# Phase 1 re-timing: input DMA cuts, PLE transpose and matmul order, input-norm work shared between ScalarE and VectorE, key/value weight split placement

A Trainium2 kernel in Tile, reviewed for correctness before it was run.

## The reference

~~~python
import math
import jax, jax.numpy as jnp
from jax import lax
import numpy as np
D_MODEL = 1024
BATCH = 1
SEQ = 512
DEPTH = 1
HEAD_DIM = 64
D_MIX = D_MODEL
SWA_WIDTH = D_MIX // 2
MOBA_WIDTH = D_MIX - SWA_WIDTH
SWA_Q_HEADS = SWA_WIDTH // HEAD_DIM
SWA_KV_HEADS = 2
SWA_KV_WIDTH = SWA_KV_HEADS * HEAD_DIM
MOBA_HEADS = MOBA_WIDTH // HEAD_DIM
N_HEADS_TOTAL = SWA_Q_HEADS + MOBA_HEADS
WINDOW = 128
SWA_BLOCK = 128
MOBA_BLOCK = 256
MOBA_TOPK = 3
MOBA_QCHUNK = 32
NUM_BUCKETS = 32
MAX_DISTANCE = 1024
PLE_DIM = 256
RMS_EPS = 1e-6
IN_SPLITS = (SWA_WIDTH, SWA_KV_WIDTH, SWA_KV_WIDTH, SWA_WIDTH,
             MOBA_WIDTH, MOBA_WIDTH, MOBA_WIDTH, MOBA_WIDTH)
IN_COLS = sum(IN_SPLITS)
kernel_name = "hybrid_swa_sink_moba_t5bias_ple"
def rms_norm(x, g):
    xf = x.astype(jnp.float32)
    r = lax.rsqrt(jnp.mean(xf * xf, axis=-1, keepdims=True) + RMS_EPS)
    return (xf * r).astype(x.dtype) * g
def rel_bucket(dist):
    n = jnp.maximum(dist, 0)
    max_exact = NUM_BUCKETS // 2
    nf = jnp.maximum(n, 1).astype(jnp.float32)
    large = max_exact + (jnp.log(nf / max_exact) / math.log(MAX_DISTANCE / max_exact)
                         * (NUM_BUCKETS - max_exact)).astype(jnp.int32)
    large = jnp.minimum(large, NUM_BUCKETS - 1)
    return jnp.where(n < max_exact, n, large)
def swa_attention(q, k, v, sinks, bias_table):
    B, S, Hq, Dh = q.shape
    Hkv = k.shape[2]
    G = Hq // Hkv
    blk = SWA_BLOCK
    nb = S // blk
    qb = q.reshape(B, nb, blk, Hkv, G, Dh)
    pad = ((0, 0), (blk, 0), (0, 0), (0, 0))
    kb = jnp.pad(k, pad).reshape(B, nb + 1, blk, Hkv, Dh)
    vb = jnp.pad(v, pad).reshape(B, nb + 1, blk, Hkv, Dh)
    kband = jnp.concatenate([kb[:, :-1], kb[:, 1:]], axis=2)
    vband = jnp.concatenate([vb[:, :-1], vb[:, 1:]], axis=2)
    logits = jnp.einsum('bnqhgd,bnkhd->bnhgqk', qb, kband).astype(jnp.float32) * (Dh ** -0.5)
    qi = jnp.arange(blk, dtype=jnp.int32)[:, None]
    kj = jnp.arange(2 * blk, dtype=jnp.int32)[None, :]
    dist = qi + blk - kj
    bias = bias_table[rel_bucket(dist)].astype(jnp.float32)
    bias = bias.reshape(blk, 2 * blk, Hkv, G).transpose(2, 3, 0, 1)
    kpos = jnp.arange(nb, dtype=jnp.int32)[:, None] * blk - blk + kj
    valid = ((dist >= 0) & (dist < WINDOW))[None] & (kpos >= 0)[:, None, :]
    logits = jnp.where(valid[None, :, None, None], logits + bias, -jnp.inf)
    sink = sinks.astype(jnp.float32).reshape(Hkv, G)[None, None, :, :, None, None]
    m = jnp.maximum(jnp.max(logits, axis=-1, keepdims=True), sink)
    e = jnp.exp(logits - m)
    probs = e / (jnp.sum(e, axis=-1, keepdims=True) + jnp.exp(sink - m))
    out = jnp.einsum('bnhgqk,bnkhd->bnqhgd', probs.astype(v.dtype), vband)
    return out.reshape(B, S, Hq * Dh)
def moba_attention(q, k, v, bias_table):
    B, S, H, Dh = q.shape
    BS = MOBA_BLOCK
    nblk = -(-S // BS)
    Sp = nblk * BS
    pad = ((0, 0), (0, Sp - S), (0, 0), (0, 0))
    q, k, v = jnp.pad(q, pad), jnp.pad(k, pad), jnp.pad(v, pad)
    kblocks = k.reshape(B, nblk, BS, H, Dh)
    vblocks = v.reshape(B, nblk, BS, H, Dh)
    kmean = jnp.mean(kblocks.astype(jnp.float32), axis=2)
    scores = jnp.einsum('bshd,bnhd->bshn', q.astype(jnp.float32), kmean)
    qblk = jnp.arange(Sp, dtype=jnp.int32) // BS
    past = jnp.arange(nblk, dtype=jnp.int32)[None, :] < qblk[:, None]
    scores = jnp.where(past[None, :, None, :], scores, -jnp.inf)
    k_sel = max(1, min(MOBA_TOPK, nblk))
    _, idx = lax.top_k(scores, k_sel)
    valid = idx < qblk[None, :, None, None]
    kbh = kblocks.transpose(0, 3, 1, 2, 4)
    vbh = vblocks.transpose(0, 3, 1, 2, 4)
    QC = MOBA_QCHUNK
    nch = Sp // QC
    q_c = q.reshape(B, nch, QC, H, Dh).transpose(1, 0, 2, 3, 4)
    idx_c = idx.reshape(B, nch, QC, H, k_sel).transpose(1, 0, 2, 3, 4)
    valid_c = valid.reshape(B, nch, QC, H, k_sel).transpose(1, 0, 2, 3, 4)
    bi = jnp.arange(B)[:, None, None, None]
    hi = jnp.arange(H)[None, None, :, None]
    hi5 = jnp.arange(H)[None, None, :, None, None]
    key_off = jnp.arange(BS, dtype=jnp.int32)
    scale = Dh ** -0.5
    def chunk_fn(args):
        qc, idxc, validc, c = args
        ksel = kbh[bi, hi, idxc]
        vsel = vbh[bi, hi, idxc]
        qpos = c * QC + jnp.arange(QC, dtype=jnp.int32)
        logit_sel = jnp.einsum('bqhd,bqhskd->bqhsk', qc, ksel).astype(jnp.float32) * scale
        kpos_sel = idxc[..., None] * BS + key_off
        dist_sel = qpos[None, :, None, None, None] - kpos_sel
        bias_sel = bias_table[rel_bucket(dist_sel), hi5].astype(jnp.float32)
        logit_sel = jnp.where(validc[..., None], logit_sel + bias_sel, -jnp.inf)
        own = (c * QC) // BS
        kown = lax.dynamic_slice_in_dim(k, own * BS, BS, axis=1)
        vown = lax.dynamic_slice_in_dim(v, own * BS, BS, axis=1)
        logit_own = jnp.einsum('bqhd,bkhd->bqhk', qc, kown).astype(jnp.float32) * scale
        dist_own = qpos[:, None] - (own * BS + key_off)[None, :]
        bias_own = bias_table[rel_bucket(dist_own)].astype(jnp.float32).transpose(0, 2, 1)
        logit_own = jnp.where((dist_own >= 0)[None, :, None, :], logit_own + bias_own[None], -jnp.inf)
        logits = jnp.concatenate([logit_sel.reshape(B, QC, H, k_sel * BS), logit_own], axis=-1)
        probs = jax.nn.softmax(logits, axis=-1).astype(v.dtype)
        p_sel = probs[..., :k_sel * BS].reshape(B, QC, H, k_sel, BS)
        p_own = probs[..., k_sel * BS:]
        return (jnp.einsum('bqhsk,bqhskd->bqhd', p_sel, vsel)
                + jnp.einsum('bqhk,bkhd->bqhd', p_own, vown))
    out = lax.map(chunk_fn, (q_c, idx_c, valid_c, jnp.arange(nch, dtype=jnp.int32)))
    out = out.transpose(1, 0, 2, 3, 4).reshape(B, Sp, H * Dh)
    return out[:, :S]
def hybrid_layer(x, p_i, norm_g, w_in, sinks, rel_bias, w_out, ple_g, w_ple_gate, w_ple_proj):
    B, S, _ = x.shape
    h = rms_norm(x, norm_g)
    proj = h @ w_in
    offs = np.cumsum(IN_SPLITS)[:-1].tolist()
    a_q, a_k, a_v, a_g, b_q, b_k, b_v, b_g = jnp.split(proj, offs, axis=-1)
    a_out = swa_attention(a_q.reshape(B, S, SWA_Q_HEADS, HEAD_DIM),
                          a_k.reshape(B, S, SWA_KV_HEADS, HEAD_DIM),
                          a_v.reshape(B, S, SWA_KV_HEADS, HEAD_DIM),
                          sinks, rel_bias[:, :SWA_Q_HEADS])
    b_out = moba_attention(b_q.reshape(B, S, MOBA_HEADS, HEAD_DIM),
                           b_k.reshape(B, S, MOBA_HEADS, HEAD_DIM),
                           b_v.reshape(B, S, MOBA_HEADS, HEAD_DIM),
                           rel_bias[:, SWA_Q_HEADS:])
    mixed = jnp.concatenate([a_out * jax.nn.silu(a_g), b_out * jax.nn.silu(b_g)], axis=-1)
    x = x + mixed @ w_out
    gate = jax.nn.sigmoid(rms_norm(x, ple_g) @ w_ple_gate)
    return x + (p_i @ w_ple_proj) * gate
def setup_inputs(seed: int = 0) -> dict:
    key = jax.random.key(seed)
    ks = jax.random.split(key, 12)
    f32 = jnp.float32
    return {
        "x": jax.random.normal(ks[0], (BATCH, SEQ, D_MODEL), f32),
        "p": jax.random.normal(ks[1], (DEPTH, BATCH, SEQ, PLE_DIM), f32),
        "norm_in": 1.0 + 0.02 * jax.random.normal(ks[2], (DEPTH, D_MODEL), f32),
        "w_in": jax.random.normal(ks[3], (DEPTH, D_MODEL, IN_COLS), f32) * D_MODEL ** -0.5,
        "sinks": 0.5 * jax.random.normal(ks[4], (DEPTH, SWA_Q_HEADS), f32),
        "rel_bias": 0.5 * jax.random.normal(ks[5], (NUM_BUCKETS, N_HEADS_TOTAL), f32),
        "w_out": jax.random.normal(ks[6], (DEPTH, D_MIX, D_MODEL), f32) * D_MIX ** -0.5,
        "ple_norm": 1.0 + 0.02 * jax.random.normal(ks[7], (DEPTH, D_MODEL), f32),
        "w_ple_gate": jax.random.normal(ks[8], (DEPTH, D_MODEL, D_MODEL), f32) * D_MODEL ** -0.5,
        "w_ple_proj": jax.random.normal(ks[9], (DEPTH, PLE_DIM, D_MODEL), f32) * (0.5 * PLE_DIM ** -0.5),
        "final_norm": 1.0 + 0.02 * jax.random.normal(ks[10], (D_MODEL,), f32),
    }
def reference(x, p, norm_in, w_in, sinks, rel_bias, w_out, ple_norm, w_ple_gate, w_ple_proj, final_norm):
    for i in range(DEPTH):
        x = hybrid_layer(x, p[i], norm_in[i], w_in[i], sinks[i], rel_bias, w_out[i],
                         ple_norm[i], w_ple_gate[i], w_ple_proj[i])
    return rms_norm(x, final_norm)
_drawn_inputs = setup_inputs
def setup_inputs(seed=0):
    import zlib
    import numpy as np
    out = dict(_drawn_inputs(seed))
    spreads = {}
    factors = {'norm_in': 8.0,
     'sinks': 54.619,
     'ple_norm': 64.0,
     'final_norm': 8.539,
     'p': 7.411,
     'w_ple_gate': 8.0,
     'w_ple_proj': 7.444}
    for name, (base, spread) in spreads.items():
        noise = np.random.default_rng([zlib.crc32(name.encode()), seed]).standard_normal(out[name].shape)
        drawn = base * np.exp(spread * noise) if base else spread * noise
        out[name] = __import__('jax').numpy.asarray(drawn.astype(out[name].dtype))
    for name, factor in factors.items():
        out[name] = (out[name] * factor).astype(out[name].dtype)
    return out
~~~

## The kernel before

This version passed the check below.

~~~python
import math
from collections import deque
from contextlib import ExitStack
import concourse.bass as bass
import concourse.tile as tile
from concourse import mybir
from concourse.masks import make_identity
from concourse._compat import with_exitstack
F32 = mybir.dt.float32
BF16 = mybir.dt.bfloat16
F32R = mybir.dt.float32r
AF = mybir.ActivationFunctionType
ALU = mybir.AluOpType
P = 128
SEQ = 512
D = 1024
NT = SEQ // P
KC = D // P
DH = 64
HA = 8
HB = 8
NBUCK = 32
PLE = 256
EPS = 1e-6
RD = D ** -0.5
SCALE = DH ** -0.5
NEG = -1.0e30
JB = 640
JA = 384
JT = JB + JA
MANUAL = {mybir.EngineType.PE, mybir.EngineType.SP}
C_AQ, C_AK, C_AG, C_BQ, C_BK, C_BV, C_BG = 0, 512, 768, 1280, 1792, 2304, 2816
@with_exitstack
def hybrid_layer_kernel(
    ctx: ExitStack,
    tc: tile.TileContext,
    x: bass.AP,
    p: bass.AP,
    norm_in: bass.AP,
    w_in: bass.AP,
    sinks: bass.AP,
    rel_bias: bass.AP,
    w_out: bass.AP,
    ple_norm: bass.AP,
    w_ple_gate: bass.AP,
    w_ple_proj: bass.AP,
    final_norm: bass.AP,
    onehot: bass.AP,
    out: bass.AP,
):
    nc = tc.nc
    x2d = x.rearrange("b (t p) d -> (b t) p d", p=P)
    p2d = p.rearrange("l b (t p) d -> (l b t) p d", p=P)
    o2d = out.rearrange("b (t p) d -> (b t) p d", p=P)
    wi = w_in.rearrange("l (k p) c -> p (l k) c", p=P)
    wo = w_out.rearrange("l (k p) c -> p (l k) c", p=P)
    wg = w_ple_gate.rearrange("l (k p) c -> p (l k) c", p=P)
    wp = w_ple_proj.rearrange("l (k p) c -> p (l k) c", p=P)
    def bcast(ap, n):
        return bass.AP(tensor=ap.tensor, offset=ap.offset, ap=[[0, P], [1, n]])
    PS = bass.MemoryType.PSUM
    cpool = ctx.enter_context(tc.tile_pool(name="cpool", bufs=1))
    wraw = ctx.enter_context(tc.tile_pool(name="wraw", bufs=2))
    whl = ctx.enter_context(tc.tile_pool(name="whl", bufs=2))
    hpool = ctx.enter_context(tc.tile_pool(name="hpool", bufs=1))
    small = ctx.enter_context(tc.tile_pool(name="small", bufs=5))
    dram = ctx.enter_context(tc.tile_pool(name="dram", bufs=1, space=bass.MemoryType.DRAM))
    psum = ctx.enter_context(tc.tile_pool(name="psum", bufs=2, space=PS))
    ctx.enter_context(tc.manual_schedule(engines=MANUAL))
    def bank(shape, name, tag):
        return psum.tile(shape, F32, name=name, tag=tag)
    def tok(t):
        return slice(t * P, (t + 1) * P)
    class Weights:
        def __init__(self, name, srcs, a=KC, pool=None, cuts=4, engines="AD"):
            self.name, self.srcs, self.a, self.cuts, self.engines = name, srcs, a, cuts, engines
            self.pool = pool or whl
            self.done, self.raw, self.flat = 0, None, None
        def load(self):
            if self.raw is not None:
                return
            self.raw = wraw.tile([P, 2048], F32, name="raw_" + self.name, tag="raw")
            v = self.raw.rearrange("p (a b) -> p a b", a=self.a)
            o = 0
            for s in self.srcs:
                nc.sync.dma_start(v[:, :, o:o + s.shape[2]], s)
                o += s.shape[2]
        def split(self):
            self.load()
            if self.flat is None:
                hi = self.pool.tile([P, 2048], F32R, name="hi_" + self.name, tag="whi")
                lo = self.pool.tile([P, 2048], F32R, name="lo_" + self.name, tag="wlo")
                self.flat = hi, lo
                self.hi = hi.rearrange("p (a b) -> p a b", a=self.a)
                self.lo = lo.rearrange("p (a b) -> p a b", a=self.a)
            if self.done == self.cuts:
                return
            hi, lo = self.flat
            w = 2048 // self.cuts
            sl = slice(self.done * w, (self.done + 1) * w)
            nc.scalar.activation(hi[:, sl], self.raw[:, sl], AF.Copy)
            e = nc.gpsimd if self.engines[1] == "P" and self.done % 2 else nc.vector
            e.tensor_sub(lo[:, sl], self.raw[:, sl], hi[:, sl].bitcast(F32))
            self.done += 1
        def finish(self):
            while self.done < self.cuts:
                self.split()
    def add_part(r, part):
        s = small.tile([P, 1], F32, name="rs")
        nc.gpsimd.tensor_add(s, epst if r is None else r, part)
        return s
    def rstd(r):
        s = small.tile([P, 1], F32, name="rs3")
        nc.gpsimd.tensor_tensor(s, r, mhalf, op=ALU.pow)
        return s
    def three(acc, sh, sl, mh, ml, first, last):
        nc.tensor.matmul(acc, sh, mh, start=first, stop=False)
        nc.tensor.matmul(acc, sh, ml, start=False, stop=False)
        nc.tensor.matmul(acc, sl, mh, start=False, stop=last)
    def split_T(hi, lo, src):
        nc.scalar.activation(hi, src, AF.Copy)
        nc.vector.tensor_sub(lo, src, hi.bitcast(F32))
    ident = cpool.tile([P, P], F32, name="ident")
    rev = cpool.tile([P, P], F32, name="rev")
    mhalf = cpool.tile([P, 1], F32, name="mhalf")
    epst = cpool.tile([P, 1], F32, name="epst")
    nsink = cpool.tile([P, HA], F32, name="nsink")
    cpool.tile([P, 8], F32, name="pad_c")
    small.tile([P, 16], F32, name="pad_s", bufs=1)
    d_tab = dram.tile([HA + HB, JT], F32, name="d_tab")
    acts = hpool.tile([P, KC, 2, SEQ], F32R, name="acts")
    ple = hpool.tile([P, NT, D], F32, name="ple")
    def chunk(name, cols, **kw):
        return Weights(name, [wi[:, :, c:c + n] for c, n in cols], **kw)
    w_akv = chunk("akv", [(C_AK, 256)])
    w_qg = [chunk(f"aqg{c}", [(C_AQ + c * P, P), (C_AG + c * P, P)]) for c in range(4)]
    w_bv = [chunk(f"bv{n}", [(C_BV + n * 256, 256)]) for n in range(2)]
    w_bkq = [chunk(f"bkq{n}", [(C_BK + n * P, P), (C_BQ + n * P, P)]) for n in range(4)]
    w_bg = [chunk(f"bg{n}", [(C_BG + n * 256, 256)]) for n in range(2)]
    def wide(src, n, name, pool=None):
        ns = slice(n * 512, (n + 1) * 512)
        return [Weights(f"{name}{n}{a}", [src[:, a * 4:(a + 1) * 4, ns]], a=4, pool=pool) for a in range(2)]
    with ExitStack() as ph1:
        ph1.enter_context(tc.manual_schedule())
        xp = ph1.enter_context(tc.tile_pool(name="xp", bufs=2))
        cp1 = ph1.enter_context(tc.tile_pool(name="cp1", bufs=1))
        p_sb = cp1.tile([P, NT, PLE], F32, name="p_sb")
        pv = p.rearrange("l b (t p) d -> p (l b t) d", p=P)
        wraw_p = cp1.tile([P, 2, 2, 512], F32, name="wraw_p")
        g_rows = cp1.tile([KC, P], F32, name="g_rows")
        nc.sync.dma_start(p_sb[:, 0:1], pv[:, 0:1])
        nc.sync.dma_start(wraw_p[:, 0, 0], wp[:, 0, 0:512])
        nc.sync.dma_start(p_sb[:, 1:4], pv[:, 1:4])
        nc.sync.dma_start(wraw_p[:, 0, 1], wp[:, 1, 0:512])
        warm = cp1.tile([P, P], BF16, name="warm")
        nc.vector.memset(warm, 0.0)
        first = cp1.tile([P, 56], F32, name="first")
        nc.scalar.activation(first[:, 0:1], warm[:, 0:1], AF.Copy)
        accw = bank([P, 512], "accw", "o")
        def warm_up(n):
            for _ in range(n):
                nc.tensor.matmul(accw[:, 0:P], warm[:, 0:P], warm, start=True, stop=True)
        warm_up(21)
        g_col = cp1.tile([P, KC], F32, name="g_col")
        x_sb = [xp.tile([P, D], F32, name="x_t", bufs=NT) for t in range(NT)]
        nc.sync.dma_start(x_sb[0], x2d[0])
        nc.sync.dma_start(g_rows, norm_in.rearrange("l (k c) -> (l k) c", c=P))
        nc.sync.dma_start(wraw_p[:, 1], wp[:, :, 512:1024])
        for t in range(1, NT):
            nc.sync.dma_start(x_sb[t], x2d[t])
        w_akv.load()
        relx = cp1.tile([DH, P], F32, name="relx")
        oh = cp1.tile([P, JT], F32, name="oh")
        nc.gpsimd.memset(relx, 0.0)
        nc.gpsimd.memset(relx[NBUCK:NBUCK + 1, 0:HA + HB], NEG)
        nc.sync.dma_start(relx[0:NBUCK, 0:HA + HB], rel_bias)
        nc.sync.dma_start(oh, onehot)
        nc.sync.dma_start(nsink, bcast(sinks, HA))
        w_qg[0].load()
        make_identity(nc, ident)
        nc.gpsimd.memset(mhalf, -0.5)
        nc.gpsimd.memset(epst, EPS)
        nc.gpsimd.memset(rev, 0.0)
        nc.gpsimd.affine_select(out=rev, in_=rev, pattern=[[1, P]], compare_op=ALU.not_equal, fill=1.0,
                                base=1 - P, channel_multiplier=1)
        def bias_tables():
            relr = cp1.tile([P, P], F32R, name="relr")
            ohr = cp1.tile([P, JT], F32R, name="ohr")
            tab = cp1.tile([HA + HB, JT], F32, name="tab")
            nc.gpsimd.tensor_scalar_mul(nsink, nsink, -1.0)
            nc.scalar.activation(relr[0:DH, :], relx, AF.Copy)
            nc.vector.tensor_sub(relr[DH:P, :], relx, relr[0:DH, :].bitcast(F32))
            nc.gpsimd.tensor_copy(ohr, oh)
            def mm():
                for n in range(2):
                    acc = bank([P, 512], "acc_tab", "o")
                    ns = slice(n * 512, (n + 1) * 512)
                    nc.tensor.matmul(acc, relr, ohr[:, ns], start=True, stop=True)
                    nc.scalar.activation(tab[:, ns], acc[0:HA + HB, :], AF.Copy)
                nc.sync.dma_start(d_tab, tab)
            return mm
        wph = whl.tile([P, 2, 2, 512], F32R, name="wph", tag="whi")
        wpl = whl.tile([P, 2, 2, 512], F32R, name="wpl", tag="wlo")
        pTh = cp1.tile([P, 2, SEQ], F32R, name="pTh")
        pTl = cp1.tile([P, 2, SEQ], F32R, name="pTl")
        def p_trans(t):
            tp = bank([P, 2, P], "tp", "tp")
            for k in range(2):
                nc.tensor.transpose(tp[:, k, :], p_sb[:, t, k * P:(k + 1) * P], ident)
            nc.scalar.activation(pTh[:, :, tok(t)], tp, AF.Copy)
            return lambda: nc.vector.tensor_sub(pTl[:, :, tok(t)], tp, pTh[:, :, tok(t)].bitcast(F32))
        rx = {}
        def x_square(t, e="A"):
            sq = xp.tile([P, D], F32, name="sq" + e, bufs=1)
            ssq = small.tile([P, 1], F32, name="ssq")
            if e == "A":
                nc.scalar.activation(sq, x_sb[t], AF.Square, scale=RD, accum_out=ssq)
                ssq = add_part(None, ssq)
            else:
                nc.vector.tensor_tensor_reduce(sq, x_sb[t], x_sb[t], 1.0 / D, epst, ALU.mult, ALU.add, ssq)
            rx[t] = rstd(ssq)
        def x_norm(t):
            nc.vector.tensor_scalar_mul(x_sb[t], x_sb[t], rx[t])
        def x_trans(k):
            tp = bank([P, SEQ], "tpx", "tp")
            for t in range(NT):
                nc.tensor.transpose(tp[:, tok(t)], x_sb[t][:, k * P:(k + 1) * P], ident)
            g = g_col[:, k:k + 1]
            nc.scalar.activation(acts[:, k, 0, :], tp, AF.Copy, scale=g)
            nc.vector.scalar_tensor_tensor(acts[:, k, 1, :], tp, g, acts[:, k, 0, :].bitcast(F32),
                                           op0=ALU.mult, op1=ALU.subtract)
        pacc = {}
        def ple_bank(t, n):
            tag = ("acc", "acc", "S", "S", "o", "o", "acc", "acc")[4 * n + t]
            pacc[t, n] = bank([P, 512], "acc_ple", tag)
        def ple_mm(t, n, k, parts=(0, 1, 2)):
            for j in parts:
                nc.tensor.matmul(pacc[t, n], (pTl if j == 1 else pTh)[:, k, tok(t)],
                                 (wpl if j == 2 else wph)[:, n, k], start=k == 0 and j == 0, stop=k == 1 and j == 2)
        def ple_out(t, n, e):
            dst = ple[:, t, n * 512:(n + 1) * 512]
            if e == "A":
                nc.scalar.activation(dst, pacc[t, n], AF.Copy)
            else:
                nc.vector.tensor_copy(dst, pacc[t, n])
        def split_ple(n, k):
            split_T(wph[:, n, k], wpl[:, n, k], wraw_p[:, n, k])
        akv = {}
        def akv_mm(k):
            for m in range(2):
                cs = slice(m * P, (m + 1) * P)
                for w_, a_ in ((w_akv.hi, 0), (w_akv.hi, 1), (w_akv.lo, 0)):
                    nc.tensor.matmul(akv[m], w_[:, k, cs], acts[:, k, a_, :],
                                     start=k == 0 and w_ is w_akv.hi and a_ == 0,
                                     stop=k == KC - 1 and w_ is w_akv.lo)
        lo0 = p_trans(0)
        gp = bank([P, KC], "gp", "o")
        warm_up(9)
        for t in range(NT):
            ple_bank(t, 0)
        lo0()
        split_ple(0, 0)
        ple_mm(0, 0, 0, (0, 1))
        warm_up(3)
        ple_mm(0, 0, 0, (2,))
        p_trans(1)()
        lo2 = p_trans(2)
        warm_up(3)
        ple_mm(1, 0, 0)
        lo2()
        lo3 = p_trans(3)
        ple_mm(2, 0, 0)
        lo3()
        split_ple(0, 1)
        ple_mm(3, 0, 0)
        nc.tensor.transpose(gp, g_rows, ident[0:KC, 0:KC])
        for t in range(NT):
            ple_mm(t, 0, 1)
        x_square(0, "D")
        split_ple(1, 0)
        nc.vector.tensor_copy(g_col, gp)
        split_ple(1, 1)
        x_square(1)
        x_norm(0)
        ple_out(0, 0, "D")
        ple_out(1, 0, "D")
        x_square(2)
        x_norm(1)
        for t in range(3):
            ple_bank(t, 1)
            for k in range(2):
                ple_mm(t, 1, k)
        x_square(3)
        ple_out(2, 0, "D")
        x_norm(2)
        ple_out(3, 0, "A")
        x_norm(3)
        ple_bank(3, 1)
        w_akv.split()
        w_akv.split()
        for m in range(2):
            akv[m] = bank([P, 512], "acc_akv", "S")
        x_trans(0)
        ple_mm(3, 1, 0)
        x_trans(1)
        ple_mm(3, 1, 1)
        tables = bias_tables()
        akv_mm(0)
        ple_out(0, 1, "D")
        ple_out(1, 1, "A")
        x_trans(2)
        akv_mm(1)
        w_akv.split()
        x_trans(3)
        akv_mm(2)
        ple_out(2, 1, "D")
        ple_out(3, 1, "A")
        x_trans(4)
        akv_mm(3)
        w_akv.split()
        w_qg[1].load()
        x_trans(5)
        tables()
        akv_mm(4)
        x_trans(6)
        akv_mm(5)
        x_trans(7)
        w_qg[0].split()
        w_qg[0].split()
        akv_mm(6)
        w_qg[0].finish()
        w_qg[2].load()
        akv_mm(7)
    opool = ctx.enter_context(ExitStack())
    with ExitStack() as ph2:
        def pool(name, bufs):
            return ph2.enter_context(tc.tile_pool(name=name, bufs=bufs, reuse_waits="tile"))
        op = pool("op", 1)
        vp = pool("vp", 1)
        qp = pool("qp", 4)
        kp = pool("kp", 4)
        bp = pool("bp", 4)
        sp = pool("sp", 6)
        pp = pool("pp", 4)
        xa = pool("xa", 2)
        sp.tile([P, 16], F32, name="pad_p", bufs=1)
        O = [op.tile([P, SEQ], F32, name=f"O_{c}") for c in range(8)]
        G = {}
        Va = vp.tile([P, NT, 2, 2, DH], F32R, name="Va")
        Vb = vp.tile([P, NT, HB, 2, DH], F32R, name="Vb")
        def toep(head, swa):
            if swa:
                b = bp.tile([P, 2, 256], F32, name="b_a", tag="b")
                src = bass.AP(tensor=d_tab.tensor, offset=d_tab.offset + head * JT + JB,
                              ap=[[1, P], [JT, 2], [1, 256]])
            else:
                b = bp.tile([P, 512], F32, name="b_b", tag="b")
                src = bass.AP(tensor=d_tab.tensor, offset=d_tab.offset + (HA + head) * JT,
                              ap=[[1, P], [1, 512]])
            nc.sync.dma_start(b, src)
            return b
        stream = deque()
        held = []
        def add(cost, fn):
            stream.append((cost, fn))
        def block(pieces, evac):
            def first():
                with tc.high_priority():
                    evac()
            for n, f in enumerate(pieces):
                add(1, f)
                if n == 0 and held:
                    add(0, held.pop())
            held.append(first)
        def run(n):
            while stream and (n > 0 or stream[0][0] == 0):
                c, f = stream.popleft()
                n -= c
                f()
        def run_all():
            while stream:
                stream.popleft()[1]()
        def proj_T(w, c0, evac):
            box = []
            def piece(k):
                def f():
                    if k == 0:
                        box.append(bank([P, 512], "acc", "acc"))
                    cs = slice(c0, c0 + P)
                    acc = box[0]
                    nc.tensor.matmul(acc, w.hi[:, k, cs], acts[:, k, 0, :], start=k == 0, stop=False)
                    nc.tensor.matmul(acc, w.hi[:, k, cs], acts[:, k, 1, :], start=False, stop=False)
                    nc.tensor.matmul(acc, w.lo[:, k, cs], acts[:, k, 0, :], start=False, stop=k == KC - 1)
                return f
            block([piece(k) for k in range(KC)], lambda: evac(box[0]))
        def proj_v(w, n, t):
            box = []
            def piece(k2):
                def f():
                    if k2 == 0:
                        box.append(bank([P, 256], "accv", "acc"))
                    for k in (2 * k2, 2 * k2 + 1):
                        three(box[0], acts[:, k, 0, tok(t)], acts[:, k, 1, tok(t)], w.hi[:, k, :], w.lo[:, k, :],
                              k == 0, k == KC - 1)
                return f
            def evac():
                av = box[0].rearrange("p (h d) -> p h d", d=DH)
                split_T(Vb[:, t, n * 4:(n + 1) * 4, 0, :], Vb[:, t, n * 4:(n + 1) * 4, 1, :], av)
            block([piece(k) for k in range(KC // 2)], evac)
        def prefetch(w_next, w_load):
            items = list(stream)
            at = [i for i, (c, _) in enumerate(items) if c == 1][-16:]
            stream.clear()
            for i, it in enumerate(items):
                if i in at:
                    j = at.index(i)
                    if j == 0:
                        add(0, w_next.load)
                        if w_load:
                            add(0, w_load.load)
                    if j in (3, 6, 9, 12):
                        add(0, w_next.split)
                stream.append(it)
        def make_q(store, acc):
            ar = acc.rearrange("p (i n) -> p i n", n=P)[:, :, ::-1]
            for s in range(2):
                q = qp.tile([P, NT, P], F32R, name="q", tag="q")
                a, b = slice(s * DH, s * DH + DH), slice(DH - s * DH, P - s * DH)
                nc.scalar.activation(q[a], ar[a], AF.Copy, scale=SCALE)
                nc.vector.scalar_tensor_tensor(q[b], ar[a], SCALE, q[a].bitcast(F32),
                                               op0=ALU.mult, op1=ALU.subtract)
                store.append(q)
        def make_k(store, acc):
            for s in range(2):
                kt = kp.tile([P, 2, SEQ], F32R, name="kt", tag="kt")
                a, b = slice(s * DH, s * DH + DH), slice(DH - s * DH, P - s * DH)
                split_T(kt[a, 0, :], kt[a, 1, :], acc[a, :])
                nc.gpsimd.dma_start(kt[b], kt[a])
                store.append(kt)
        def make_va(acc):
            vT = xa.tile([P, SEQ], F32, name="vT", tag="aux")
            nc.vector.tensor_copy(vT, acc)
            tpv = bank([P, NT, 2, DH], "tpv", "tp")
            def f():
                for t in range(NT):
                    nc.tensor.transpose(tpv[:, t].rearrange("p g d -> p (g d)"), vT[:, tok(t)], ident)
                split_T(Va[:, :, :, 0, :], Va[:, :, :, 1, :], tpv)
            items = list(stream)
            stream.clear()
            stream.extend(items[:12] + [(0, f)] + items[12:])
        def raw_g(c, acc):
            g = op.tile([P, SEQ], F32, name=f"G_{c}", tag=f"G_{c % 4}")
            if c < 7:
                nc.scalar.activation(g, acc, AF.Copy)
            else:
                with tc.issue_after(last_exp[0].ins):
                    nc.scalar.activation(g, acc, AF.Silu)
            G[c] = g
        def silu_gate(c):
            (nc.vector if c >= 6 else nc.gpsimd).tensor_mul(O[c], O[c], G[c])
        def silu(c):
            with tc.issue_after(last_exp[0].ins):
                nc.scalar.activation(G[c], G[c], AF.Silu)
        last_exp = [None]
        def swa_scores(c, i, q, kt, bias):
            lo_k = 0 if i else P
            w = 256 - lo_k
            k0 = (i - 1) * P + lo_k
            S = bank([P, 2, 256], "S", "S")
            st = sp.tile([P, 2, 260], F32, name="st", tag="st")
            nm = small.tile([P, 2], F32, name="nm")
            sm = small.tile([P, 2], F32, name="sm")
            ri = small.tile([P, 2], F32, name="ri")
            nc.gpsimd.tensor_copy(st[:, :, 256], nsink[:, 2 * c:2 * c + 2])
            for s in range(2):
                for j in range(2):
                    nc.tensor.matmul(S[:, s, lo_k:], q[s][:, i, :], kt[:, j, k0:k0 + w],
                                     start=j == 0, stop=j == 1)
            for s in range(2):
                nc.vector.tensor_tensor_reduce(st[:, s, lo_k:256], S[:, s, lo_k:], bias[:, s, lo_k:], -1.0,
                                               nsink[:, 2 * c + s:2 * c + s + 1], ALU.add, ALU.min,
                                               nm[:, s:s + 1])
                last_exp[0] = nc.scalar.activation(st[:, s, lo_k:257], st[:, s, lo_k:257], AF.Exp,
                                     bias=nm[:, s:s + 1], scale=-1.0, accum_out=sm[:, s:s + 1])
            def norm():
                pv = st[:, :, P:2 * P]
                if i:
                    nc.gpsimd.tensor_add(pv, pv, st[:, :, 0:P])
                nc.vector.reciprocal(ri, sm)
                for s in range(2):
                    nc.vector.tensor_scalar_mul(pv[:, s], pv[:, s], ri[:, s:s + 1])
            return st, norm
        def swa_trans(i, st):
            tp = bank([P, 2 * P], "tp2", "tp")
            for s in range(2):
                nc.tensor.transpose(tp[:, tok(s)], st[:, s, P:2 * P], rev)
            pt = pp.tile([P, 2, 2, 2 * P], F32R, name="pta", tag="pt")
            if not i:
                return lambda: split_T(pt[:, 0, 1, :], pt[:, 1, 1, :], tp), pt
            def part():
                split_T(pt[:, 0, 1, :], pt[:, 1, 1, :], tp)
                for b, sign in ((0, -1), (1, 1)):
                    nc.gpsimd.affine_select(out=pt[:, :, b, :].rearrange("p j (s q) -> p j s q", s=2),
                                            in_=pt[:, :, 1, :].rearrange("p j (s q) -> p j s q", s=2),
                                            pattern=[[0, 2], [0, 2], [sign, P]], compare_op=ALU.is_ge, fill=0.0,
                                            base=b - 1, channel_multiplier=-sign)
            return part, pt
        def swa_av(c, i, pt, oacc):
            steps = [(b, j) for b in range(0 if i else 1, 2) for j in range(2)]
            for n, (b, j) in enumerate(steps):
                nc.tensor.matmul(oacc[:, i % 2, :], Va[:, i - 1 + b, c // 2].rearrange("p a d -> p (a d)"),
                                 pt[:, j, b, :], start=n == 0, stop=n == len(steps) - 1)
        def swa_evac(c, i2, oacc):
            aux = xa.tile([DH, 512], F32, name="aux", tag="aux")
            nc.scalar.activation(aux, oacc[DH:P].rearrange("p i n -> p (i n)"), AF.Copy)
            of = oacc.rearrange("p i (s q) -> p i s q", s=2)
            av = aux.rearrange("p (i s q) -> p i s q", i=2, s=2)
            for s in range(2):
                dst = O[c][s * DH:(s + 1) * DH, i2 * 256:(i2 + 1) * 256].rearrange("p (i q) -> p i q", i=2)
                nc.vector.tensor_add(dst, of[0:DH, :, s, :], av[:, :, s, :])
        def moba_scores(h, i, q, kt, bias):
            w = (i + 1) * P
            S = bank([P, 512], "Sb", "S")
            st = sp.tile([P, 520], F32, name="stb", tag="st")
            nm = small.tile([P, 1], F32, name="nmb")
            sm = small.tile([P, 1], F32, name="smb")
            ri = small.tile([P, 1], F32, name="rib")
            for j in range(2):
                nc.tensor.matmul(S[:, :w], q[:, i, :], kt[:, j, :w], start=j == 0, stop=j == 1)
            nc.vector.tensor_tensor_reduce(st[:, :w], S[:, :w], bias[:, 512 - w:], -1.0, 1.0e38,
                                           ALU.add, ALU.min, nm)
            last_exp[0] = nc.scalar.activation(st[:, :w], st[:, :w], AF.Exp, bias=nm, scale=-1.0, accum_out=sm)
            def norm():
                nc.vector.reciprocal(ri, sm)
                if i == 3:
                    nc.scalar.activation(st[:, :w], st[:, :w], AF.Copy, scale=ri)
                else:
                    nc.vector.tensor_scalar_mul(st[:, :w], st[:, :w], ri)
            return st, norm
        GRP = ([0], [1], [2, 3])
        def moba_trans(g, sts):
            tp = bank([P, 512], "tpb", "tp")
            o = 0
            for j in GRP[g]:
                for i in range(j, NT):
                    nc.tensor.transpose(tp[:, o:o + P], sts[i][:, tok(j)], rev)
                    o += P
            pt = pp.tile([P, 2, 512], F32R, name="pt", tag="pt")
            return lambda: split_T(pt[:, 0, :o], pt[:, 1, :o], tp[:, :o]), pt
        def moba_av(h, g, pt, oacc):
            o = 0
            for j in GRP[g]:
                w = SEQ - j * P
                for l in range(2):
                    nc.tensor.matmul(oacc[:, j * P:], Vb[:, j, h].rearrange("p a d -> p (a d)"),
                                     pt[:, l, o:o + w], start=j == 0 and l == 0, stop=j == 3 and l == 1)
                o += w
        def moba_evac(h, oacc):
            c, s = 4 + h // 2, h % 2
            aux = xa.tile([DH, 512], F32, name="auxb", tag="aux")
            nc.scalar.activation(aux, oacc[DH:P, :], AF.Copy)
            nc.vector.tensor_add(O[c][s * DH:(s + 1) * DH, :], oacc[0:DH, :], aux)
        ka, qa, kb, qb = [], {c: [] for c in range(4)}, {n: [] for n in range(4)}, {n: [] for n in range(4)}
        early = ExitStack()
        early.enter_context(tc.manual_schedule())
        make_k(ka, akv[0])
        order = w_qg + [w_bv[0], w_bkq[0], w_bkq[1], w_bv[1], w_bkq[2], w_bkq[3]] + w_bg
        late = wide(wo, 0, "wo")
        nxt = {id(w): order[n + 1] if n + 1 < len(order) else late[0] for n, w in enumerate(order)}
        nx2 = {id(w): (order + late)[n + 2] for n, w in enumerate(order)}
        def ahead(w):
            prefetch(nxt[id(w)], nx2[id(w)])
        for c in range(4):
            w = w_qg[c]
            proj_T(w, 0, lambda acc, c=c: make_q(qa[c], acc))
            proj_T(w, P, lambda acc, c=c: raw_g(c, acc))
            ahead(w)
        def bv(n):
            for t in range(NT):
                proj_v(w_bv[n], n, t)
            ahead(w_bv[n])
        def bkq(n):
            proj_T(w_bkq[n], 0, lambda acc: make_k(kb[n], acc))
            proj_T(w_bkq[n], P, lambda acc: make_q(qb[n], acc))
            ahead(w_bkq[n])
        bv(0)
        bkq(0)
        bkq(1)
        bv(1)
        bkq(2)
        bkq(3)
        for n in range(2):
            for m in range(2):
                proj_T(w_bg[n], m * P, lambda acc, c=4 + 2 * n + m: raw_g(c, acc))
            ahead(w_bg[n])
        add(0, held.pop())
        make_va(akv[1])
        class Pace:
            def __init__(self):
                self.owed = 0.0
            def __call__(self, n):
                self.owed += n
                k = int(self.owed)
                self.owed -= k
                run(k)
        pace = Pace()
        run(14)
        early.close()
        SW = 88 - 14
        per = SW / 16.0
        tq, aq_ = deque(), deque()
        biases = {0: toep(0, True), 1: toep(2, True)}
        oaccs = {}
        def swa_burst(us):
            new, norms, pts = [], [], []
            for u in us:
                c, i = divmod(u, 4)
                if i == 0 and c + 2 < 4:
                    biases[c + 2] = toep(2 * (c + 2), True)
                st, norm = swa_scores(c, i, qa[c], ka[c // 2], biases[c])
                new.append((c, i, st))
                norms.append(norm)
            while tq:
                c1, i1, st1 = tq.popleft()
                sp_, pt = swa_trans(i1, st1)
                sp_()
                pts.append((c1, i1, pt))
            for norm in norms:
                norm()
            while aq_:
                c2, i2, pt2 = aq_.popleft()
                if i2 % 2 == 0:
                    oaccs[c2] = bank([P, 2, 256], "oacc", "o")
                swa_av(c2, i2, pt2, oaccs[c2])
                if i2 % 2 == 1:
                    swa_evac(c2, i2 // 2, oaccs[c2])
            tq.extend(new)
            aq_.extend(pts)
            pace(2 * per)
        for u in range(0, 16, 2):
            swa_burst((u, u + 1))
        bb = {h: toep(h, False) for h in range(2)}
        per = 3.5
        for _ in range(2):
            swa_burst(())
        for c in range(4):
            silu(c)
        run(12)
        left = sum(c for c, _ in stream)
        per = (left - 10) / 32.0
        sts, ptq, ob = {}, deque(), {}
        def moba_burst(h, b):
            norms, new = [], []
            for i in (2 * b, 2 * b + 1):
                if h < HB:
                    if i == 0 and h + 2 < HB:
                        bb[h + 2] = toep(h + 2, False)
                    sts[h, i], norm = moba_scores(h, i, qb[h // 2][h % 2], kb[h // 2][h % 2], bb[h])
                    norms.append(norm)
                if b and 0 < h <= HB:
                    sp_, pt = moba_trans(i - 1, [sts[h - 1, k] for k in range(NT)])
                    sp_()
                    new.append((h - 1, i - 1, pt))
            while ptq:
                h2, g2, pt2 = ptq.popleft()
                if g2 == 0:
                    ob[h2] = bank([P, 512], "oaccb", "o")
                moba_av(h2, g2, pt2, ob[h2])
                if g2 == 2:
                    moba_evac(h2, ob[h2])
            if not b and 0 < h <= HB:
                sp_, pt = moba_trans(0, [sts[h - 1, k] for k in range(NT)])
                sp_()
                new.append((h - 1, 0, pt))
            for norm in norms:
                norm()
            ptq.extend(new)
            pace(2 * per)
        for n in range(16):
            moba_burst(*divmod(n, 2))
            if n in (0, 2, 3, 5):
                silu_gate((0, 2, 3, 5).index(n))
        per = 2.0
        for n in range(16, 19):
            moba_burst(*divmod(n, 2))
            if n == 16:
                for c in range(4, 7):
                    silu(c)
                for c in (4, 5):
                    silu_gate(c)
        run_all()
        for c in range(KC):
            if c >= 6:
                silu_gate(c)
            split_T(acts[:, c, 0, :], acts[:, c, 1, :], O[c])
    with ExitStack() as ph3:
        def pool3(name, bufs):
            return ph3.enter_context(tc.tile_pool(name=name, bufs=bufs, reuse_waits="tile"))
        whl2 = pool3("whl2", 2)
        xq = pool3("xq", 1)
        ep = pool3("ep", 2)
        g_ple = xq.tile([P, D], F32, name="g_ple")
        nc.sync.dma_start(g_ple, bcast(ple_norm, D))
        g_fin = xq.tile([P, D], F32, name="g_fin")
        nc.sync.dma_start(g_fin, bcast(final_norm, D))
        x2 = []
        for t in range(NT):
            x_t = xq.tile([P, D], F32, name=f"x2_{t}")
            nc.sync.dma_start(x_t, x2d[t])
            x2.append(x_t)
        h2 = xq.tile([P, KC, 2, SEQ], F32R, name="h2")
        ssq = {}
        w_late = [late, wide(wo, 1, "wo", whl2), wide(wg, 0, "wg"), wide(wg, 1, "wg", whl2)]
        flat_late = [w for pair in w_late for w in pair]
        split_seq = deque(w for w in flat_late for _ in range(4))
        def ahead3(n):
            for _ in range(n):
                if split_seq:
                    w = split_seq.popleft()
                    w.split()
                    nx = flat_late.index(w) + 1
                    if w.done == w.cuts and nx + 1 < len(flat_late):
                        flat_late[nx + 1].load()
        def square(t, key, cols):
            sq = ep.tile([P, 512], F32, name="sq2", tag="sq", bufs=1)
            ss = small.tile([P, 1], F32, name="ssq2", bufs=12)
            w = cols.stop - cols.start
            nc.scalar.activation(sq[:, :w], x2[t][:, cols], AF.Square, scale=RD, accum_out=ss)
            ssq[t, key] = add_part(ssq.get((t, key)), ss)
        def half(n):
            return slice(n * 512, (n + 1) * 512)
        def row_piece(acc, src, w, t, k, cols=slice(0, 512)):
            ww = w[k // 4]
            three(acc, src[:, k, 0, tok(t)], src[:, k, 1, tok(t)], ww.hi[:, k % 4, cols], ww.lo[:, k % 4, cols],
                  k == 0, k == KC - 1)
        def x2_evac(t, n, acc):
            nc.vector.tensor_add(x2[t][:, half(n)], acc, x2[t][:, half(n)])
            square(t, 0, half(n))
        h2t = {}
        def h2_norm(t):
            r = rstd(ssq[t, 0])
            h2t[t] = ep.tile([P, D], F32, name="h2_t", tag="row")
            for n in range(2):
                nc.vector.scalar_tensor_tensor(h2t[t][:, half(n)], x2[t][:, half(n)], r, g_ple[:, half(n)],
                                               op0=ALU.mult, op1=ALU.mult)
        def h2_trans(t):
            for hf in range(2):
                tp = bank([P, 4, P], "tp3", "tp")
                for k in range(4):
                    kk = hf * 4 + k
                    nc.tensor.transpose(tp[:, k, :], h2t[t][:, kk * P:(kk + 1) * P], ident)
                ks = slice(hf * 4, hf * 4 + 4)
                split_T(h2[:, ks, 0, tok(t)], h2[:, ks, 1, tok(t)], tp)
        for w in late:
            while split_seq and split_seq[0] is w:
                ahead3(1)
        accs = [bank([P, 512], "acc3", "S" if t < 2 else "acc") for t in range(NT)]
        for k in range(KC):
            for t in range(NT):
                row_piece(accs[t], acts, w_late[0], t, k)
            ahead3(1)
        tags = deque(["o", "o", "acc", "acc", "S", "S"] * 3)
        pend = [lambda t=t: x2_evac(t, 0, accs[t]) for t in range(NT)]
        for f in pend:
            f()
        trans_q = deque()
        for t in range(NT):
            acc = bank([P, 512], "acc4", tags.popleft())
            for k in range(KC):
                row_piece(acc, acts, w_late[1], t, k)
                if k == 7 and trans_q:
                    h2_trans(trans_q.popleft())
                if k % 4 == 3:
                    ahead3(1)
            x2_evac(t, 1, acc)
            h2_norm(t)
            trans_q.append(t)
        def g_evac(t, cols, acc, w, last):
            sg = ep.tile([P, 512], F32, name="sg3", tag="sg")
            nc.scalar.activation(sg[:, :w], acc, AF.Sigmoid)
            nc.vector.tensor_mul(sg[:, :w], sg[:, :w], ple[:, t, cols])
            nc.vector.tensor_add(x2[t][:, cols], x2[t][:, cols], sg[:, :w])
            if last:
                ss = small.tile([P, 1], F32, name="ssl")
                nc.vector.tensor_tensor_reduce(sg[:, :w], x2[t][:, cols], x2[t][:, cols], 1.0 / D, ssq[t, 1],
                                               ALU.mult, ALU.add, ss)
                ssq[t, 1] = ss
            else:
                square(t, 1, cols)
        def finish(t):
            r = rstd(ssq[t, 1])
            for e, cols in ((nc.vector, slice(0, 608)), (nc.scalar, slice(608, D))):
                y = ple[:, t, cols]
                if e is nc.vector:
                    e.tensor_scalar_mul(y, y, r)
                    nc.sync.dma_start(o2d[t][:, cols], y)
                else:
                    e.activation(y, y, AF.Copy, scale=r)
                    (nc.scalar if t == NT - 1 else nc.sync).dma_start(o2d[t][:, cols], y)
        ph3.enter_context(tc.manual_schedule())
        gf_ps = None
        for n in range(2):
            for t in range(NT):
                last = n == 1 and t == NT - 1
                if n == 1 and t == 1:
                    gf_ps = bank([P, 512], "gf_ps", "tp")
                    nc.scalar.activation(gf_ps, g_fin[:, half(1)], AF.Copy)
                parts = [slice(0, 512)] if not last else [slice(0, 256), slice(256, 512)]
                for cols in parts:
                    w = cols.stop - cols.start
                    acc = bank([P, 512], "acc5", tags.popleft())
                    for k in range(KC):
                        row_piece(acc[:, :w], h2, w_late[2 + n], t, k, cols)
                        if k == 7 and trans_q:
                            h2_trans(trans_q.popleft())
                        if k % 4 == 3:
                            ahead3(2)
                    full = slice(n * 512 + cols.start, n * 512 + cols.stop)
                    g_evac(t, full, acc[:, :w], w, last)
                    if not last:
                        nc.vector.tensor_mul(ple[:, t, full], x2[t][:, full], g_fin[:, full])
                if last:
                    nc.vector.tensor_mul(ple[:, t, half(n)], x2[t][:, half(n)], gf_ps)
                if n == 1:
                    finish(t)
_INS = ["x", "p", "norm_in", "w_in", "sinks", "rel_bias", "w_out", "ple_norm", "w_ple_gate", "w_ple_proj",
        "final_norm"]
_OUTS = [((1, 512, 1024), "float32")]
def _onehot():
    import numpy as np
    n = np.arange(SEQ)
    large = 16 + np.floor(np.log(np.maximum(n, 1) / 16.0) / math.log(64.0) * 16 + 1e-9).astype(np.int64)
    bucket = np.where(n < 16, n, np.minimum(large, NBUCK - 1))
    oh = np.zeros((2, DH, JT), np.float32)
    for j in range(JB):
        d = 511 - j
        oh[:, bucket[d] if d >= 0 else NBUCK, j] = 1.0
    for j in range(JA):
        d = 255 - j
        oh[:, bucket[d] if 0 <= d < 128 else NBUCK, JB + j] = 1.0
    return oh.reshape(P, JT)
def kernel(**inputs):
    import numpy as _np
    import concourse.bacc as _bacc
    import concourse.tile as _tile
    from concourse import mybir as _mybir
    from concourse.bass_utils import run_bass_kernel_spmd as _run
    nc = _bacc.Bacc("TRN2", target_bir_lowering=False, num_devices=1)
    arrays, args = {}, []
    vals = [(name, inputs[name]) for name in _INS] + [("onehot", _onehot())]
    for name, v in vals:
        a = _np.ascontiguousarray(v)
        arrays[f"in_{name}_dram"] = a
        args.append(nc.dram_tensor(f"in_{name}_dram", a.shape, _mybir.dt.from_np(a.dtype), kind="ExternalInput").ap())
    for i, (shape, dtype) in enumerate(_OUTS):
        dt = _mybir.dt.from_np(_np.dtype(dtype))
        args.append(nc.dram_tensor(f"out_{i}_dram", shape, dt, kind="ExternalOutput").ap())
    with _tile.TileContext(nc) as tc:
        hybrid_layer_kernel(tc, *args)
    r = _run(nc, [arrays], core_ids=[0])
    got = tuple(r.results[0][f"out_{i}_dram"] for i in range(len(_OUTS)))
    return got[0]
~~~

## The change

The change shortens the start of the kernel, before the first projection. Input DMAs are cut so that the first slices of `p` and of the key/value weight land earlier, and the `p` transposes are reordered around the PLE matmuls and the warm-up matmuls. The last token tile's sum of squares and the last two tiles' normalisations are divided between ScalarE and VectorE. The key/value weight splits are moved so that only the first quarter precedes `x_trans(0)`.

~~~diff
--- before.py
+++ after.py
@@ -75,16 +75,17 @@
         def __init__(self, name, srcs, a=KC, pool=None, cuts=4, engines="AD"):
             self.name, self.srcs, self.a, self.cuts, self.engines = name, srcs, a, cuts, engines
             self.pool = pool or whl
             self.done, self.raw, self.flat = 0, None, None
-        def load(self):
+        def load(self, cuts=()):
             if self.raw is not None:
                 return
             self.raw = wraw.tile([P, 2048], F32, name="raw_" + self.name, tag="raw")
             v = self.raw.rearrange("p (a b) -> p a b", a=self.a)
             o = 0
             for s in self.srcs:
-                nc.sync.dma_start(v[:, :, o:o + s.shape[2]], s)
+                for j0, j1 in zip((0, *cuts), (*cuts, self.a)):
+                    nc.sync.dma_start(v[:, j0:j1, o:o + s.shape[2]], s[:, j0:j1])
                 o += s.shape[2]
         def split(self):
             self.load()
             if self.flat is None:
@@ -149,9 +150,10 @@
         wraw_p = cp1.tile([P, 2, 2, 512], F32, name="wraw_p")
         g_rows = cp1.tile([KC, P], F32, name="g_rows")
         nc.sync.dma_start(p_sb[:, 0:1], pv[:, 0:1])
         nc.sync.dma_start(wraw_p[:, 0, 0], wp[:, 0, 0:512])
-        nc.sync.dma_start(p_sb[:, 1:4], pv[:, 1:4])
+        nc.sync.dma_start(p_sb[:, 1:2], pv[:, 1:2])
+        nc.sync.dma_start(p_sb[:, 2:4], pv[:, 2:4])
         nc.sync.dma_start(wraw_p[:, 0, 1], wp[:, 1, 0:512])
         warm = cp1.tile([P, P], BF16, name="warm")
         nc.vector.memset(warm, 0.0)
         first = cp1.tile([P, 56], F32, name="first")
@@ -167,9 +169,9 @@
         nc.sync.dma_start(g_rows, norm_in.rearrange("l (k c) -> (l k) c", c=P))
         nc.sync.dma_start(wraw_p[:, 1], wp[:, :, 512:1024])
         for t in range(1, NT):
             nc.sync.dma_start(x_sb[t], x2d[t])
-        w_akv.load()
+        w_akv.load(cuts=(2,))
         relx = cp1.tile([DH, P], F32, name="relx")
         oh = cp1.tile([P, JT], F32, name="oh")
         nc.gpsimd.memset(relx, 0.0)
         nc.gpsimd.memset(relx[NBUCK:NBUCK + 1, 0:HA + HB], NEG)
@@ -220,8 +222,23 @@
                 nc.vector.tensor_tensor_reduce(sq, x_sb[t], x_sb[t], 1.0 / D, epst, ALU.mult, ALU.add, ssq)
             rx[t] = rstd(ssq)
         def x_norm(t):
             nc.vector.tensor_scalar_mul(x_sb[t], x_sb[t], rx[t])
+        def x_square_last(t):
+            parts = []
+            for e, cols in (("A", slice(0, 512)), ("D", slice(512, D))):
+                sq = xp.tile([P, D], F32, name="sq" + e, bufs=1)
+                ss = small.tile([P, 1], F32, name="ssq")
+                xs = x_sb[t][:, cols]
+                if e == "A":
+                    nc.scalar.activation(sq[:, cols], xs, AF.Square, scale=RD, accum_out=ss)
+                else:
+                    nc.vector.tensor_tensor_reduce(sq[:, cols], xs, xs, 1.0 / D, epst, ALU.mult, ALU.add, ss)
+                parts.append(ss)
+            rx[t] = rstd(add_part(*parts))
+        def x_norm_last(t):
+            nc.vector.tensor_scalar_mul(x_sb[t][:, 0:512], x_sb[t][:, 0:512], rx[t])
+            nc.scalar.activation(x_sb[t][:, 512:D], x_sb[t][:, 512:D], AF.Copy, scale=rx[t])
         def x_trans(k):
             tp = bank([P, SEQ], "tpx", "tp")
             for t in range(NT):
                 nc.tensor.transpose(tp[:, tok(t)], x_sb[t][:, k * P:(k + 1) * P], ident)
@@ -260,26 +277,27 @@
             ple_bank(t, 0)
         lo0()
         split_ple(0, 0)
         ple_mm(0, 0, 0, (0, 1))
-        warm_up(3)
+        lo1 = p_trans(1)
+        lo1()
         ple_mm(0, 0, 0, (2,))
-        p_trans(1)()
-        lo2 = p_trans(2)
         warm_up(3)
         ple_mm(1, 0, 0)
+        lo2 = p_trans(2)
         lo2()
         lo3 = p_trans(3)
+        lo3()
+        warm_up(2)
         ple_mm(2, 0, 0)
-        lo3()
         split_ple(0, 1)
         ple_mm(3, 0, 0)
         nc.tensor.transpose(gp, g_rows, ident[0:KC, 0:KC])
         for t in range(NT):
             ple_mm(t, 0, 1)
+        nc.vector.tensor_copy(g_col, gp)
         x_square(0, "D")
         split_ple(1, 0)
-        nc.vector.tensor_copy(g_col, gp)
         split_ple(1, 1)
         x_square(1)
         x_norm(0)
         ple_out(0, 0, "D")
@@ -289,23 +307,23 @@
         for t in range(3):
             ple_bank(t, 1)
             for k in range(2):
                 ple_mm(t, 1, k)
-        x_square(3)
+        x_square_last(3)
+        x_norm_last(2)
+        w_akv.split()
+        x_norm_last(3)
         ple_out(2, 0, "D")
-        x_norm(2)
         ple_out(3, 0, "A")
-        x_norm(3)
         ple_bank(3, 1)
-        w_akv.split()
-        w_akv.split()
         for m in range(2):
             akv[m] = bank([P, 512], "acc_akv", "S")
         x_trans(0)
         ple_mm(3, 1, 0)
         x_trans(1)
         ple_mm(3, 1, 1)
         tables = bias_tables()
+        w_akv.split()
         akv_mm(0)
         ple_out(0, 1, "D")
         ple_out(1, 1, "A")
         x_trans(2)
~~~

## The check

The check is the build for the chip, then a run in the instruction-level simulator with its race detector on. The run must end, and the outputs must be finite and agree with the reference within bounds. The ways it can end:

A. it passes
B. a data race: two accesses to the same memory (SBUF, PSUM or DRAM) that nothing orders, a PSUM bank conflict among them
C. a semaphore race: a wait that different increments can meet, or an increment or clear that is not ordered with a wait and can change what the wait sees
D. deadlock or hang: instructions wait on each other for ever, whether the build finds the cycle, the simulator stops, or the run times out
E. NaN or inf turns up in an output or on the way
F. wrong values: finite, but they differ from the reference by more than the check allows
G. a read of memory that was never written or still holds another tile's data, or an access out of bounds
H. the build refuses the kernel: no space, an operand or instruction that the hardware rules do not allow, or a check of the builder such as low-precision accumulation
I. the chip stops the program with an error

## The review, before the run

Phase 1 runs under a full `manual_schedule()`, so written order is engine order. The main risks are a cross-engine cycle over PSUM slots and a consumer emitted before its producer.

**PSUM tag `tp` (2 slots).** The order is `p_trans(0..3)`, then `x_trans(0..7)`. `p_trans(2)` needs the slot freed by `lo0()`, and `p_trans(3)` needs the one freed by `lo1()`.
- VectorE order is lo0, the sub of `split_ple(0, 0)`, lo1, lo2, lo3.
- ScalarE order is pTh0, wph00, pTh1, pTh2, pTh3, wph01.
- TensorE order is T0, mm(0; 0,1), T1, mm(0; 2), mm1, T2, T3, mm2, mm3.

Every wait points to an earlier emission, so there is no cycle. Each `ple_mm(t, 0, 0)` follows the `lo` that writes `pTl[:, :, tok(t)]`.

**Tag `o`.** First writes are accw, gp, pacc[0,1], pacc[1,1], then the two `acc_tab` banks. The last `warm_up(2)` precedes the gp transpose, so accw is not written after its slot can pass on. `tensor_copy(g_col, gp)` now stands ahead of `x_square(0, "D")`. Its transpose follows `ple_mm(3, 0, 0)`, whose VectorE inputs (lo3, first `wpl`) are earlier in VectorE order.

**Tags `acc` and `S`.** pacc[2,1] and pacc[3,1] wait on `ple_out(0,0)` and `ple_out(1,0)`, which are emitted earlier. The akv banks wait on `ple_out(2,0)` and `ple_out(3,0)`. These now follow `x_norm_last(3)` but still precede `akv_mm(0)`. Neither `x_square_last` nor `x_norm_last` waits on TensorE. Each accumulation group keeps its own bank, so one group's start flag cannot clear another's bits.

**Weight cuts.** `zip((0, *cuts), (*cuts, self.a))` gives (0,2),(2,8) for akv and one full range otherwise, including `a=4` for `wide`. One split covers 512 flat columns, which is two k of 256. `w_akv.split()` is still called four times: before `x_norm_last(3)`, after `bias_tables()`, after `akv_mm(1)` and after `akv_mm(3)`. So k=0,1 is ready before `akv_mm(0)`, k=2,3 before `akv_mm(2)`, k=4,5 before `akv_mm(4)` and k=6,7 before `akv_mm(6)`. The first split reads `raw[:, 0:512]`, exactly what the first cut writes. `w_qg[1].load()`, which reuses the akv raw slot, still follows the fourth split.

**Sum of squares.** The ScalarE half uses `scale=RD`, so it gives sum/1024 with no eps. The VectorE half is seeded with `epst`. `add_part(*parts)` adds the two, so eps enters once. Columns 0:512 and 512:D cover the row.

**Normalisation.** ScalarE and VectorE write disjoint halves. Both wait for `rx[t]`, which depends on both reads of `x_sb[3]`, so the write-after-read is ordered. In-place `AF.Copy` with a [P,1] `scale` already appears in `moba_scores`. The Trainium skill's ScalarE page allows a per-partition scale pointer and computes in fp32.

**Slots and space.** `ssq` now has five tiles (1+1+1+2) in five slots. `rs3` holds four live values in five. `sqA` and `sqD` keep their shape and `bufs=1`. Each is written only by its own engine and never read as data, so the half-written last tiles expose nothing. SBUF layout is unchanged, so phase 2 reuse is too.

**DMA.** `p_sb` rows 0, 1 and 2:4 cover all four tiles. The two added transfers write disjoint ranges, and no SP wait depends on a later SP instruction.

The place that deserves least trust is the block from `x_square_last(3)` to `akv_mm(0)`. Normalisation, weight splitting and PSUM evacuation all changed order there on two engines. Traced per engine, each wait is met by earlier work.

Chances: A 95%, B 1%, C 0.5%, D 1%, E 0.3%, F 1%, G 0.5%, H 0.5%, I 0.2%.

Forecast: A

## The result

The version passed the check. It also gave the right result on a Trainium2 chip.

## Which parts matter

Each of these was run through the same check:

- the change without its part at lines 86 to 153 (from `nc.sync.dma_start(v[:, :, o:o + s.shape[2]], s)`) of the kernel before: passed the check

## Why

The full version passed the check and gave the right result on the chip. The change without its part at lines 86 to 153, which holds the DMA loop in `load` and the cut of the `p_sb` transfer, also passed. So the rest of the change does not lean on the finer transfers. The finer transfers on the old order were not run. The slips named below were not run either.

**Weight cuts.** For `w_akv`, `zip((0, *cuts), (*cuts, self.a))` gives (0, 2) and (2, 8). With no cuts it gives (0, `self.a`), the whole range. A row of k holds 256 columns, so the first transfer fills flat columns 0 to 511, and one split reads 2048 / 4 = 512 columns. Ranges that stopped short of `self.a` would have left raw weights unwritten, and the simulator fills such bytes with NaN.

**Split before use.** Dependencies follow emission order, so a split has to stand above the matmuls that read its columns. The first `w_akv.split()` stands before `x_norm_last(3)` and covers k = 0, 1. The second stands before `akv_mm(0)` and covers k = 2, 3. The other two follow `akv_mm(1)` and `akv_mm(3)` and cover k = 4, 5 and k = 6, 7. Each call does the next quarter, so two calls must stand above `akv_mm(2)`: with one, that matmul would have read a quarter of `hi` and `lo` that nothing had written.

**PLE transposes.** `lo1()` stands before `ple_mm(1, 0, 0)`, `lo2()` before `ple_mm(2, 0, 0)` and `lo3()` before `ple_mm(3, 0, 0)`. Each writes the `pTl` columns that the matmul reads. The `tp` tag has two slots: the third transpose takes the one that `lo0()` was last to read, the fourth the one of `lo1()`. Both calls are emitted earlier, and their VectorE instructions wait on nothing later on TensorE.

**Tag `o`.** The first writes are `accw`, `gp`, then the banks of `ple_bank(0, 1)` and `ple_bank(1, 1)`. The last use of `accw` is `warm_up(2)`, above all of those matmuls. A warm-up left below `ple_mm(1, 1, 0)` could have closed a cycle on TensorE: the PLE matmul, earlier in order, would wait for a slot held until the later warm-up had run. The copy `nc.vector.tensor_copy(g_col, gp)` moved up, so it frees the `gp` slot at an earlier point in VectorE's order than before.

**Sum of squares.** ScalarE contributes sum / 1024 over columns 0 to 511 through `scale=RD`. VectorE contributes sum / 1024 over the rest, seeded with `epst`. `add_part(*parts)` adds the two, so the mean is over 1024 and the epsilon enters once. Dividing each half by 512 would have doubled the mean and shrunk the row by about 1.41.

**Normalisation in place.** Two engines overwrite disjoint halves of `x_sb[t]`. The danger is that one engine overwrites columns the other is still squaring. Both writes take `rx[t]`, which is computed from both partial sums for tile 3 and from the whole-row sum for tile 2, so every read has finished. `x_trans` reads both halves and comes later.

**Slots.** `ssq` goes from four tiles to five, one for each of tiles 0 to 2 and two for tile 3, and `small` has `bufs=5`. `sqA` and `sqD` keep their shape and `bufs=1`, so the SBUF layout is the old one.

The evidence does not show whether the change saves time, nor which of these orders have slack to spare.

## On a chip

A simulator pass leaves open whatever PSUM contents an earlier kernel left; the Trainium skill's PSUM page describes this. In the code, the accumulation groups touched here begin with a matmul that has `start` set. The run on the chip gave the right result, so such contents did not spoil that run.

## The review in hindsight

The forecast of A was right. The deciding step was the per-engine listing, ending in "Every wait points to an earlier emission, so there is no cycle", together with the split count that puts "k=0,1 is ready before `akv_mm(0)`, k=2,3 before `akv_mm(2)`". Those two, with the paragraphs on tags `o`, `acc` and `S` (the listing covers the `tp` slots), close the likeliest failures, a slot cycle and a read before a write. The write-after-read on `x_sb[3]` was also closed by the right link, the common dependence on `rx[t]`.

One gap remains. The review spoke of accumulation flags but not of ScalarE and VectorE reading the same PSUM bank in `p_trans`. The line that closes it is the subtraction, which reads `tp` and also `pTh[:, :, tok(t)]`: VectorE must wait for ScalarE's copy out of that bank.

## What to carry to other kernels

When manually ordered code is re-timed, list each engine's order again and check that every producer is emitted above its consumer and that no earlier instruction waits for a slot held by a later one on the same engine. When a row operation is divided between two engines, check that the constants still describe the whole row, that a seed enters once, and that in-place writes depend on both engines' reads. When a transfer is cut, check that the ranges meet and reach the end, and compare the cut with the piece that the first consumer reads.
